# A change to a kernel

A Trainium2 kernel in raw Bass. Each change is traced through the code before it is run; then its result is given, and at the end why.

## The inputs

From the reference program:

~~~python
D_MODEL = 1024
BATCH = 1
SEQ = 1024
DEPTH = 2
GRID_W = 64
CTX_LEN = 256
N_EVEN = (DEPTH + 1) // 2
N_ODD = DEPTH // 2
MOD_CHUNKS = 6
EPS = 1e-6
CHUNK = 128
GMLP_GROUP_W = 128
D_GMLP = D_MODEL // 2
GMLP_GROUPS = D_GMLP // GMLP_GROUP_W
FOURIER_GROUP_W = 128
D_FOURIER = D_MODEL // 2
FOURIER_GROUPS = D_FOURIER // FOURIER_GROUP_W
EVEN_IN = 2 * D_GMLP + D_FOURIER
EVEN_MIX = D_GMLP + D_FOURIER
HEAD_DIM = 64
N_HEADS = (D_MODEL // 2) // HEAD_DIM
N_KV_HEADS = 2
Q_PER_KV = N_HEADS // N_KV_HEADS
WINDOW = 128
ATT_BLOCK = 128
AXIS_DIM = HEAD_DIM // 2
ROPE_BASE = 10000.0
D_CONV = D_MODEL // 2
CONV_WIDTH = 3
Q_W = N_HEADS * HEAD_DIM
KV_W = N_KV_HEADS * HEAD_DIM
ODD_SPLITS = (Q_W, Q_W + KV_W, Q_W + 2 * KV_W, Q_W + 2 * KV_W + D_CONV, Q_W + 2 * KV_W + 2 * D_CONV)
ODD_IN = Q_W + 2 * KV_W + 3 * D_CONV
ODD_MIX = Q_W + D_CONV
N_EXPERTS = 64
TOP_K = 6
D_EXPERT = 256
D_SHARED = 256
ROUTED_SCALE = 2.5
EXPERT_BLOCK = 128
_drawn_inputs = setup_inputs
def setup_inputs(seed: int = 0) -> dict:
    key = jax.random.key(seed)
    k = jax.random.split(key, 26)
    d = D_MODEL
    def nrm(kk, shape, scale):
        return jax.random.normal(kk, shape, jnp.float32) * scale
    return {
        "x": nrm(k[0], (BATCH, SEQ, d), 1.0),
        "c": nrm(k[1], (BATCH, d), 1.0),
        "ctx": nrm(k[2], (BATCH, CTX_LEN, d), 1.0),
        "c_ctx": nrm(k[3], (d,), 1.0),
        "ada_w": nrm(k[4], (DEPTH, d, MOD_CHUNKS * d), 0.01),
        "ada_b": nrm(k[5], (DEPTH, MOD_CHUNKS * d), 0.02),
        "norm1_g": 1.0 + nrm(k[6], (DEPTH, d), 0.02),
        "norm2_g": 1.0 + nrm(k[7], (DEPTH, d), 0.02),
        "ev_w_in": nrm(k[8], (N_EVEN, d, EVEN_IN), d ** -0.5),
        "ev_w_s": nrm(k[9], (N_EVEN, GMLP_GROUPS, CHUNK, CHUNK), CHUNK ** -0.5),
        "ev_b_s": 1.0 + nrm(k[10], (N_EVEN, GMLP_GROUPS, CHUNK), 0.02),
        "ev_w_out": nrm(k[11], (N_EVEN, EVEN_MIX, d), EVEN_MIX ** -0.5),
        "od_w_in": nrm(k[12], (N_ODD, d, ODD_IN), d ** -0.5),
        "od_q_norm_g": 1.0 + nrm(k[13], (N_ODD, HEAD_DIM), 0.02),
        "od_k_norm_g": 1.0 + nrm(k[14], (N_ODD, HEAD_DIM), 0.02),
        "od_sink": nrm(k[15], (N_ODD, N_HEADS), 0.5),
        "od_conv_w": nrm(k[16], (N_ODD, CONV_WIDTH, D_CONV), CONV_WIDTH ** -0.5),
        "od_w_out": nrm(k[17], (N_ODD, ODD_MIX, d), ODD_MIX ** -0.5),
        "router_w": nrm(k[18], (DEPTH, d, N_EXPERTS), d ** -0.5),
        "router_b": nrm(k[19], (DEPTH, N_EXPERTS), 0.01),
        "exp_w_gate": nrm(k[20], (DEPTH, N_EXPERTS, d, D_EXPERT), d ** -0.5),
        "exp_w_up": nrm(k[21], (DEPTH, N_EXPERTS, d, D_EXPERT), d ** -0.5),
        "exp_w_down": nrm(k[22], (DEPTH, N_EXPERTS, D_EXPERT, d), D_EXPERT ** -0.5),
        "sh_w_gate": nrm(k[23], (DEPTH, d, D_SHARED), d ** -0.5),
        "sh_w_up": nrm(k[24], (DEPTH, d, D_SHARED), d ** -0.5),
        "sh_w_down": nrm(k[25], (DEPTH, D_SHARED, d), D_SHARED ** -0.5),
    }
def setup_inputs(seed=0):
    import zlib
    import numpy as np
    out = dict(_drawn_inputs(seed))
    spreads = {}
    factors = {'ctx': 4.28,
     'c_ctx': 2.861,
     'norm1_g': 3.633,
     'ev_b_s': 5.468,
     'od_q_norm_g': 49.982,
     'od_k_norm_g': 48.606,
     'od_sink': 8.0,
     'norm2_g': 3.302}
    for name, (base, spread) in spreads.items():
        noise = np.random.default_rng([zlib.crc32(name.encode()), seed]).standard_normal(out[name].shape)
        drawn = base * np.exp(spread * noise) if base else spread * noise
        out[name] = __import__('jax').numpy.asarray(drawn.astype(out[name].dtype))
    for name, factor in factors.items():
        out[name] = (out[name] * factor).astype(out[name].dtype)
    return out
~~~

## The kernel

This version passes the check below. Parts that the changes do not touch are left out, as marked.

~~~python
from contextlib import ExitStack
import numpy as np
import concourse.bass as bass
from concourse import mybir
F32, BF16, I32, U32 = mybir.dt.float32, mybir.dt.bfloat16, mybir.dt.int32, mybir.dt.uint32
ALU = mybir.AluOpType
ACT = mybir.ActivationFunctionType
AX = mybir.AxisListType
ds = bass.ds
P = 128
D = 1024
KT = D // P
SEQ, CTX = 1024, 256
LT, CT = SEQ // P, CTX // P
NT = LT + CT
TOK = SEQ + CTX
# ... lines 17 to 19 left out
HEADS, KVH, DH = 8, 2, 64
QW, KVW = HEADS * DH, KVH * DH
ODD_IN = QW + 2 * KVW + 3 * HALF
ROPE = DH // 4
NE, TOPK, DE = 64, 6, 256
SCALE_ROUTED = 2.5
# ... lines 26 to 32 left out
UNIT = P // 2
HALF_Y = TOK
NBLK = blocks_bound(TOK)
TABLE = NBLK + 4
# ... lines 37 to 44 left out
class Machine:
    def __init__(self, nc, ctx, io):
        self.nc, self.ctx, self.io, self.sems = nc, ctx, io, {}
        def sb(name, shape, dt=F32):
            return ctx.enter_context(nc.sbuf_tensor(name, shape, dt))
        self.ht = sb("ht", [P, KT * TOK])
        self.arena = sb("arena", [P, W_COLS + KT * TOK])
        self.w = self.arena[:, 0:W_COLS]
        self.mx = self.arena[:, W_COLS:W_COLS + KT * TOK]
        self.bc = sb("bc", [P, 4 * D])
        self.gt = sb("gt", [P, 2 * D])
        self.st = sb("st", [P, 2 * D])
        self.kv = sb("kv", [P, NT * 2 * KVW])
        self.ident = sb("ident", [P, P])
        self.ones = sb("ones", [P, P], BF16)
        self.before = sb("before", [P, P], BF16)
        self.iota_e = sb("iota_e", [P, NE])
        self.iota_unit = sb("iota_unit", [P, 2])
        self.iota_rank = sb("iota_rank", [P, 2])
        self.band = sb("band", [P, 3 * P])
# ... lines 65 to 71 stand in the diff
        self.regs = self.kv[0:1, 1024:1024 + 4 * P + 2].bitcast(I32)
        self.ps = ctx.enter_context(nc.psum_tensor("ps", [P, 8 * BANK], F32))
# ... lines 74 to 77 left out
        self.h2 = dram("h2", [TOK, D])
# ... lines 79 to 82 left out
    def sem(self, name):
        if name not in self.sems:
            self.sems[name] = self.ctx.enter_context(self.nc.semaphore(name))
# ... lines 86 to 94 left out
def settle(eng, sem):
    eng.sem_inc(sem)
def bcast(row, parts=P):
# ... lines 98 to 103 stand in the diff
        self.mine = []
    def signals(self, stage, names):
        return [self.own(f"{stage}_{name}") for name in names.split()]
# ... lines 107 to 115 left out
    def dve(self, dve):
        pass
    def pe(self, pe):
        pass
class Setup(Stage):
    def __init__(self, m):
        super().__init__(m)
        self.made, self.loaded = self.signals("setup", "made loaded")
    def sync(self, sp):
        m, io = self.m, self.m.io
# ... lines 126 to 153 left out
class Modulation(Stage):
# ... lines 155 to 157 left out
    COLS = MOD // GROUPS
    def __init__(self, m, layer):
        super().__init__(m)
        self.product, self.rows, self.ready, self.stored = self.signals("mod", "product rows ready stored")
        self.layer = layer
        self.slab = [self.own(f"weights_part{i}") for i in range(self.RING)]
# ... lines 164 to 167 left out
        m, io, L = self.m, self.m.io, self.layer
# ... lines 169 to 186 left out
        m, te = self.m, self.nc.tensor
# ... lines 188 to 195 left out
    def dve(self, dve):
        m, v = self.m, self.nc.vector
        row = m.ht[:, 0:self.COLS]
        dve.wait_ge(self.rows, 16 * 2 * self.GROUPS)
        dve.wait_ge(self.product, KT)
        v.tensor_tensor(row, m.ps[:, 0:self.COLS], m.mx[:, 0:self.COLS], ALU.add)
        dve.drain()
        for g in range(self.GROUPS):
            c = slice(2 * BANK, 3 * BANK) if g % 2 == 0 else slice(0, BANK)
            part = row[32 * g:32 * g + 32, c]
            last = v.scalar_tensor_tensor(part, part, 1.0, m.mx[32 * g:32 * g + 32, self.COLS:self.COLS + BANK],
                                          ALU.add, ALU.mult)
        last.then_inc(self.ready, 1)
class NormIn(Stage):
    def __init__(self, m, layer):
        super().__init__(m)
        self.mods, self.x_new, self.squared, self.varied, self.rooted = self.signals("norm", "mods x_new squared varied rooted")
        self.hready, self.transposed, self.hta, self.htd = self.signals("norm", "hready transposed hta htd")
        self.rows, self.rows_out = self.signals("in", "rows rows_out")
        self.layer = layer
        self.xl = [self.own(f"in_x{i}") for i in range(2)]
        self.xs = [self.own(f"in_xs{i}") for i in range(2)]
        self.wl = self.own(f"in_w")
        if layer == 0:
            self.win, self.cols, self.tiles = EVEN_IN, [(HALF, HALF)], range(NT)
        else:
            self.win, self.cols, self.tiles = ODD_IN, [(0, QW), (QW, 2 * KVW)], range(NT)
# ... lines 223 to 237 left out
        m, io, L = self.m, self.m.io, self.layer
        win = io["ev_w_in" if L == 0 else "od_w_in"][0].rearrange("(p k) n -> p k n", k=KT)
        for i, (row, seg) in enumerate(((0, 1), (0, 0), (1, 1), (1, 0))):
# ... lines 241 to 339 left out
        m, te = self.m, self.nc.tensor
# ... lines 341 to 364 left out
        last = te.transpose(m.ps[:, bank * BANK + k * P:bank * BANK + (k + 1) * P], by_slab[:, k, :], m.ident[:, :])
# ... lines 366 to 368 left out
    def __init__(self, m):
        super().__init__(m)
        self.ws, self.wst, self.wst_sb, self.gelu_v, self.stats = self.signals("mix", "ws wst wst_sb gelu_v stats")
        self.std, self.vn, self.product, self.done, self.spatial = self.signals("mix", "std vn product done spatial")
        self.gated, self.bias, self.zero, self.zeroed = self.signals("mix", "gated bias zero zeroed")
    def sync(self, sp):
        m, io = self.m, self.m.io
# ... lines 376 to 394 left out
        m, te = self.m, self.nc.tensor
# ... lines 396 to 420 left out
        for q, (_, slab, c0, n) in enumerate(self.chunks()):
# ... lines 422 to 454 left out
        bias = m.st[:, 0:512].rearrange("p (g n) -> p g n", g=4)
# ... lines 456 to 464 left out
    def __init__(self, m, out):
        super().__init__(m)
        self.out = out
        self.channel_in = self.own("mix_channel_in")
        self.tables, self.channel, self.spread_a, self.spread_d, self.cosine = self.signals("mix", "tables channel spread_a spread_d cosine")
        self.sine, self.sin_sb, self.folded, self.ctx_sum, self.ctx_out = self.signals("mix", "sine sin_sb folded ctx_sum ctx_out")
    def sync(self, sp):
        m, io = self.m, self.m.io
# ... lines 473 to 481 left out
        m, te = self.m, self.nc.tensor
# ... lines 483 to 512 left out
        small = m.w[:, 8704:8704 + CT * 512].rearrange("p (t s n) -> p t s n", t=CT, s=2)
# ... lines 514 to 534 left out
    def dve(self, dve):
        m, v, H = self.m, self.nc.vector, self.H
        for t in range(NT):
            dve.wait_ge(self.channel, t + 1)
            v.tensor_copy(self.spectrum(t)[:, 512:1024], m.bank(2 * (t % 2) + 1)).then_inc(self.spread_d, 1)
        for g in range(4):
            out = m.mx[:, (4 + g) * TOK:(4 + g) * TOK + SEQ]
            cosines, sines = m.bank(3 * (g % 2)), m.st[:, (g % 2) * 512:(g % 2 + 1) * 512]
            dve.wait_ge(self.cosine, g + 1)
            dve.wait_ge(self.sin_sb, g + 1)
            v.tensor_tensor(out[:, 0:H], cosines, sines, ALU.subtract)
            v.tensor_copy(out[:, H:H + 1], m.bank(3 * (g % 2) + 2, 1))
            v.tensor_tensor(out[:, SEQ - 1:H:-1], cosines[:, 1:H], sines[:, 1:H], ALU.add).then_inc(self.folded, 1)
# ... lines 548 to 553 left out
    def __init__(self, m, own, layer):
        self.m, self.nc, self.layer = m, m.nc, layer
        self.product, self.rows, self.passed, self.evacuated = (own(f"side_{x}") for x in ("product", "rows", "passed", "evacuated"))
        self.ready, self.stored = own("side_ready"), own("side_stored")
        self.chunk = [own(f"side_chunk{i}") for i in range(self.RING)]
# ... lines 559 to 566 left out
        m, io, L, g = self.m, self.m.io, self.layer, self.nc.gpsimd
        bias = io["ada_b"][L].rearrange("(q g n) -> g q n", q=3, g=4)
# ... lines 569 to 589 left out
        m, te = self.m, self.nc.tensor
# ... lines 591 to 609 left out
        last = v.scalar_tensor_tensor(part[half, :], part[half, :], 1.0, self.gain()[half, :], ALU.add, ALU.mult)
        if q == 2:
            last.then_inc(self.ready, 1)
class MixOut(Stage):
    def __init__(self, m, layer, tiles):
        super().__init__(m)
        self.mods, self.x_new, self.squared, self.varied, self.rooted = self.signals("norm", "mods x_new squared varied rooted")
        self.hready, self.transposed, self.hta, self.htd = self.signals("norm", "hready transposed hta htd")
        self.wl, self.product, self.gated_y, self.logit, self.logit_out = self.signals("out", "wl product gated_y logit logit_out")
        self.layer, self.tiles = layer, tiles
        self.wout_at, self.hrow_at = self.W_OUT[layer], self.W_HROW[layer]
        self.router_at, self.junk_at = self.wout_at + KT * D, self.hrow_at + 2 * D
        self.xl = [self.own(f"out_x{i}") for i in range(2)]
# ... lines 623 to 625 left out
        self.shared_w = m.sem("route_shared_w")
    def logit_bank(self, t):
        c = 6 * BANK + (t % 2) * NE
        return self.m.ps[:, c:c + NE]
# ... lines 630 to 641 left out
    def load_weights(self, sp):
        m, io, L = self.m, self.m.io, self.layer
# ... lines 644 to 654 left out
    def prefetch_shared(self, sp):
        m, io, L = self.m, self.m.io, self.layer
        for part in expert_parts(m, SHARED_AT[L], io["sh_w_gate"][L], io["sh_w_up"][L], io["sh_w_down"][L]):
            sp.dma_start(*part).then_inc(self.shared_w, 16)
    def sync(self, sp):
        m, io, L = self.m, self.m.io, self.layer
        for i, (row, seg) in enumerate(((0, 4), (0, 3), (1, 4), (1, 3))):
            sp.dma_start(m.bc[:, i * D:(i + 1) * D],
                         bcast(m.modrow[L, row, seg * D:(seg + 1) * D])).then_inc(self.mods, 16)
# ... lines 664 to 669 stand in the diff
                tok = slice(t * P, (t + 1) * P)
# ... lines 671 to 692 left out
    def act(self, act):
        m, a = self.m, self.nc.scalar
        n = self.tiles
        for t in range(n + 2):
# ... lines 697 to 703 left out
            if 1 <= t <= n:
                u = t - 1
                act.wait_ge(self.transposed, u + 1)
                a.copy(self.ht_part(u, 0), m.bank(4).rearrange("p (k n) -> p k n", k=4)).then_inc(self.hta, 1)
# ... lines 708 to 722 stand in the diff
                        self.side.take(dve, q)
            if t < n:
                c = 0 if t < LT else 1
                dve.wait_ge(self.product, t + 1)
# ... lines 727 to 742 left out
                v.tensor_tensor(self.hrow(t), self.hrow(t), m.bc[:, (2 * c + 1) * D:(2 * c + 2) * D],
                                ALU.add).then_inc(self.hready, 1)
            if t >= 1:
# ... lines 746 to 751 stand in the diff
        pe.wait_ge(self.wl, 64 if self.layer else 32)
# ... lines 753 to 783 left out
class OddProjections(Stage):
# ... lines 785 to 790 left out
    def __init__(self, m):
        super().__init__(m)
        self.tables, self.means, self.std, self.product, self.gin_out = self.signals("mix", "tables means std product gin_out")
        self.z_out, self.out_done = self.signals("mix", "z_out out_done")
    def sync(self, sp):
        m, io = self.m, self.m.io
# ... lines 797 to 813 left out
        m, te = self.m, self.nc.tensor
# ... lines 815 to 926 left out
class Attention(Stage):
    UNITS = LT * HEADS // KVH
# ... lines 929 to 943 left out
        self.pt_d, self.product, self.r_made, self.r_sb, self.o_out = self.signals("mix", "pt_d product r_made r_sb o_out")
# ... lines 945 to 978 left out
    def small(self, i, n):
        o = self.SMALL_AT + (i % 4) * 10 + 2 * n
        return self.m.ht[:, o:o + 2]
# ... lines 982 to 984 left out
        m, io = self.m, self.m.io
# ... lines 986 to 998 left out
        m, te = self.m, self.nc.tensor
# ... lines 1000 to 1004 left out
        def score(i):
            t, j = divmod(i, 4)
            n, first = self.band_width(t), self.key_tiles(t)[0]
            lhs = [self.qt(t)[h * DH:(h + 1) * DH, j, :] for h in range(KVH)]
            for h in range(KVH):
                te.matmul(m.bank(h, n), lhs[h], self.kt(h, first, n), start=True, stop=True)
            for h in range(KVH):
                last = te.matmul(m.bank(2 + h, CTX), lhs[h], self.kt(h, LT, CTX), start=True, stop=True)
            last.then_inc(self.scored, 1)
# ... lines 1014 to 1125 left out
    def dve(self, dve):
# ... lines 1127 to 1132 left out
        mask = m.band[:, :]
# ... lines 1134 to 1139 left out
        for s in range(self.UNITS + 2):
            t, j = divmod(s, 4)
            if s < self.UNITS:
                n = self.band_width(t)
                at = P if t == 0 else 0
# ... lines 1145 to 1165 left out
            if s >= 2:
                i = s - 2
                if len(self.groups[i]) == 3:
                    dve.wait_ge(self.turned, self.upto[i])
                    if i // 4 >= 2:
                        dve.wait_ge(self.product, i // 4 - 1)
                    self.take_group(v.tensor_copy, i, 2).then_inc(self.pt_d, 1)
                if j == 3 and t >= 1:
# ... lines 1174 to 1191 stand in the diff
        self.scattered = m.sem(f"route_scattered_{layer}")
        self.layer, self.n, self.experts = layer, tiles, experts
    def gt(self, at, n):
        return self.m.gt[:, at:at + n]
    def table_rows(self):
# ... lines 1197 to 1209 stand in the diff
        sp.wait_ge(self.expert_out, 64)
        sp.dma_start(m.regs[0:1, 0:4 * P], m.block_expert.rearrange("c b -> (c b)").unsqueeze(0)).then_inc(self.regs_in, 16)
        sp.wait_ge(self.regs_in, 16)
# ... lines 1213 to 1221 left out
    def multiply(self, engine, t):
        st = self.m.st
        return engine.tensor_tensor(st[:, D + 512:D + 768], st[:, D:D + 256], st[:, D + 256:D + 512], ALU.mult)
    def pool(self, pool):
# ... lines 1226 to 1228 left out
        ent = self.gt(self.ENT, n * TOPK * 2).bitcast(I32).rearrange("p (i c) -> p i c", c=2)
# ... lines 1230 to 1232 left out
        for t in range(self.ON_POOL):
            pool.wait_ge(self.silu_done, 2 * t + 2)
            if t:
                pool.wait_ge(self.h_t, t)
            self.multiply(g, t).then_inc(self.h_made, 1)
        pool.wait_ge(self.default_stored, 16)
        pool.wait_ge(self.placed, 1)
# ... lines 1240 to 1245 stand in the diff
        m, te, n = self.m, self.nc.tensor, self.n
        w = m.arena[:, SHARED_AT[self.layer]:SHARED_AT[self.layer] + SLOT]
        def turn_h(t):
            pe.wait_ge(self.h_made, t + 1)
# ... lines 1250 to 1252 left out
        def down(t):
# ... lines 1254 to 1258 left out
        for t in range(n):
# ... lines 1260 to 1264 left out
            if t:
                down(t - 1)
            if t == 1:
                self.ranks(pe)
        turn_h(n - 1)
# ... lines 1270 to 1287 stand in the diff
                act.wait_ge(self.down, t)
            a.copy(m.st[:, D + 768:D + 1024], m.bank(2, 256)).then_inc(self.ht_sb, 1)
        def y_out(t):
# ... lines 1291 to 1297 stand in the diff
        for t in range(n):
            if t:
                h_out(t - 1)
            act.wait_ge(self.gate_up, t + 1)
            if t:
                act.wait_ge(self.h_made, t)
            a.activation(m.st[:, D:D + 256], m.bank(t % 2)[:, 0:256], ACT.Silu).then_inc(self.silu_done, 1)
            a.copy(m.st[:, D + 256:D + 512], m.bank(t % 2)[:, 256:512]).then_inc(self.silu_done, 1)
# ... lines 1306 to 1365 stand in the diff
        pad, pend, pstart = self.gt(self.PAD, NE), self.gt(self.PEND, NE), self.gt(self.PSTART, NE)
        filled, incl = self.gt(self.FILLED, NE), self.gt(self.INCL, NE)
        v.tensor_scalar(cnt, counts, float(UNIT - 1), None, ALU.add)
# ... lines 1369 to 1373 left out
        v.tensor_scalar(filled, pad, 0.0, None, ALU.is_gt)
        v.tensor_tensor_scan(pend, self.gt(self.ONES, NE), pad, 0.0, ALU.mult, ALU.add)
        dve.drain()
# ... lines 1377 to 1388 stand in the diff
        v.tensor_scalar(blk, dest, 7, None, ALU.logical_shift_right)
        dve.drain()
        v.tensor_copy(row, blk)
        dve.drain()
# ... lines 1393 to 1402 stand in the diff
        units, as_int = self.gt(self.UNITS, 4), self.gt(self.UNITS_I, 4).bitcast(I32)
        last, ends = self.gt(self.LASTRANK, 1), self.gt(self.LASTRANK + 1, 2).bitcast(I32)
        for i in range(2):
            v.tensor_scalar(below[i], pend, m.iota_unit[:, i:i + 1], None, ALU.is_le)
# ... lines 1407 to 1418 left out
        v.tensor_scalar(units[:, 2:3], units[:, 2:3], float(NE - 1), None, ALU.min)
        v.tensor_scalar(units[:, 3:4], units[:, 3:4], float(UNIT), None, ALU.add)
# ... lines 1421 to 1427 stand in the diff
    cut = lambda o, k: m.arena[:, ds(at + o, n)].rearrange("p (k n) -> p k n", k=k)
    return [(cut(0, KT), gate.rearrange("(p k) n -> p k n", k=KT)),
            (cut(n, KT), up.rearrange("(p k) n -> p k n", k=KT)),
            (cut(2 * n, 2), down.rearrange("(p k) n -> p k n", k=2))]
def gate_up_product(te, bank, tile, w):
    both = w.rearrange("p (h k n) -> p k h n", h=2, k=KT)
    for k in range(KT):
        last = te.matmul(bank.rearrange("p (h n) -> p h n", h=2), tile(k), both[:, k], start=(k == 0), stop=(k == KT - 1))
# ... lines 1436 to 1438 left out
def down_product(te, m, h_t, w, bank):
    down = w.rearrange("p (k n) -> p k n", k=2)
# ... lines 1441 to 1445 left out
class Experts(Stage):
    def __init__(self, m, layer, tiles):
        super().__init__(m)
        self.index, self.x_t, self.gate_up = self.signals("moe", "index x_t gate_up")
        self.silu_done, self.h_made, self.h_t, self.ht_sb, self.down = self.signals("moe", "silu_done h_made h_t ht_sb down")
        self.y_d, self.y_free, self.pool_settled = self.signals("moe", "y_d y_free pool_settled")
        self.held_gu, self.held_d = self.signals("moe", "held_gu held_d")
        self.layer, self.nblk = layer, blocks_bound(tiles * P)
        self.w_gu = [self.own(f"moe_w{i}") for i in range(RING)]
        self.w_down = [self.own(f"weights_part{i}") for i in range(RING)]
        self.xl = [m.sem(f"moe_rows{i}_{layer}") for i in range(2)]
        self.added = m.sem(f"moe_added_{layer}")
    def weights(self, e, slot):
        io, L = self.m.io, self.layer
        return expert_parts(self.m, self.at(slot), *(
            io[f"exp_w_{s}"][L, ds(e, 1)].rearrange("o r n -> (o r) n") for s in ("gate", "up", "down")))
    def at(self, rank):
        return ((rank + FIRST_SLOT[self.layer]) % RING) * SLOT
# ... lines 1464 to 1473 left out
    def rank(self, eng, unit, b):
        return eng.value_load(self.m.regs[0:1, ds(unit * P + b, 1)], min_val=0, max_val=NE - 1)
    def loaded(self, eng, rank, sems, count):
        for slot in range(RING):
            eng.wait_ge(sems[slot], ((rank + (RING - slot)) // RING) * count + 1)
    def held(self, parity):
        return self.m.ht[:, parity * 2 * KT * DE:(parity + 1) * 2 * KT * DE]
# ... lines 1481 to 1494 left out
    def sync(self, sp):
# ... lines 1496 to 1527 left out
        for slot in range(RING):
            loads = (NE - slot + RING - 1) // RING
            sp.wait_ge(self.w_gu[slot], 32 * loads + 1)
            sp.wait_ge(self.w_down[slot], 16 * loads + 1)
    def rows(self, parity):
# ... lines 1533 to 1551 stand in the diff
            pool.sem_inc(self.y_free)
            settle(pool, self.pool_settled)
            g.indirect_dma_start(out=m.y[self.layer], out_offset=bass.IndirectOffsetOnAxis(ap=m.index[:, at:at + 1], axis=0),
# ... lines 1555 to 1565 stand in the diff
        pool.wait_ge(self.index, final + 5)
        scatter(final, 2, 10)
        pool.wait_ge(self.added, 16 * final + 16)
        for parity in range(2):
            pool.wait_ge(self.xl[parity], ((final + (5 - parity)) // 2) * 64)
        settle(pool, self.pool_settled)
    def pe(self, pe):
        m, te = self.m, self.nc.tensor
# ... lines 1574 to 1582 left out
        def down(b, rank):
# ... lines 1584 to 1587 left out
            ring = m.arena[:, ds(w + 2 * KT * DE, 2 * D)].rearrange("p (k n) -> p k n", k=2)
            held = self.held_down().rearrange("p (k n) -> p k n", k=2)
# ... lines 1590 to 1596 left out
        def body(b, parity, first):
            if not first:
                turn_h(b - 1)
            rank = self.rank(pe, 0, b)
# ... lines 1601 to 1603 left out
            ring = m.arena[:, ds(w, 2 * KT * DE)].rearrange("p (h k n) -> p k h n", h=2, k=KT)
            held = self.held(parity).rearrange("p (h k n) -> p k h n", h=2, k=KT)
# ... lines 1606 to 1610 left out
            last.then_inc(self.gate_up, 1)
            if not first:
                down(b - 1, self.rank(pe, 0, b - 1))
        final = self.blocks(pe, body)
        turn_h(final)
# ... lines 1616 to 1621 stand in the diff
            act.wait_ge(self.h_t, b + 1)
            act.wait_ge(self.down, b + 1)
            a.copy(m.st[:, D + 512:D + 768], m.bank(3, 256)).then_inc(self.ht_sb, 1)
        def hold_down(b):
            rank = self.rank(act, 1, b)
# ... lines 1627 to 1640 stand in the diff
                hold_down(b - 1)
# ... lines 1642 to 1686 stand in the diff
            if not first:
                y_out(b - 1, 1 - parity)
        final = self.blocks(dve, body)
        v.tensor_copy(m.index[:, 10:11], m.rows_of[:, ds(final + 4, 1), 4:5].rearrange("p b c -> p (b c)")).then_inc(self.index, 1)
        y_out(final, 2, True)
class Output(Stage):
    ON_POOL = (2, 5, 7)
    def __init__(self, m):
        super().__init__(m)
        self.scaled_d, self.scaled_p, self.ready_d, self.ready_p = self.signals("final", "scaled_d scaled_p ready_d ready_p")
        self.out_done = self.own("final_out")
        self.yl = [self.own(f"final_y{t}") for t in range(LT)]
        self.gl = self.own("final_gate")
# ... lines 1700 to 1705 left out
    def gate(self):
# ... lines 1707 to 1734 left out
    def dve(self, dve):
        m, v = self.m, self.nc.vector
        dve.wait_ge(self.gl, 16)
        for i, t in enumerate(x for x in range(LT) if x not in self.ON_POOL):
            dve.wait_ge(self.yl[t], 48)
            v.tensor_tensor(self.y(t), self.y(t), self.y2(t), ALU.add).then_inc(self.scaled_d, 1)
            dve.wait_ge(self.scaled_d, 2 * i + 1)
            v.tensor_tensor(self.y(t), self.y(t), self.gate(), ALU.mult).then_inc(self.scaled_d, 1)
            dve.wait_ge(self.scaled_d, 2 * i + 2)
            v.tensor_tensor(self.x(t), self.x(t), self.y(t), ALU.add).then_inc(self.ready_d, 1)
def build(nc, io, upto=99):
# ... lines 1746 to 1748 left out
        experts = [Experts(m, 0, NT), Experts(m, 1, LT)]
# ... lines 1750 to 1799 left out
    small = (np.stack([c, -s], 1) / np.sqrt(CTX * n)).reshape(CT, P, 2 * CTX).transpose(1, 0, 2).reshape(P, -1)
# ... lines 1801 to 1811 left out
def kernel(**inputs):
# ... lines 1813 to 1817 left out
    io = {name: nc.dram_tensor(name, a.shape, mybir.dt.from_np(a.dtype), kind="ExternalInput").ap()
          for name, a in arrays.items()}
    io["out"] = nc.dram_tensor("out", (1, SEQ, D), F32, kind="ExternalOutput").ap()
    build(nc, io)
    return run_bass_kernel_spmd(nc, [arrays], core_ids=[0]).results[0]["out"]
~~~

## The check

Each version is built for the chip and then run in the instruction-level simulator with its race detector on. The run must end, and the outputs must be finite and agree with the reference within bounds. A version can fail by a data race, a semaphore race, a deadlock, NaN or inf, wrong values, a read of memory that it has not written, or a refusal by the build. The simulator fills memory that was never written with NaN and refuses most reads of bytes that still belong to an earlier tile.

## Change 1, to the kernel above

~~~diff
--- before.py
+++ after.py
@@ -65,7 +65,7 @@
         self.cond = sb("cond", [P, KT, 32])
         self.ss = sb("ss", [P, NT])
         self.rstd = sb("rstd", [P, NT])
-        self.logits = self.kv[:, 0:NT * NE].rearrange("p (t e) -> p t e", e=NE)
+        self.choice = Choice(self)
         self.slots = sb("slots", [P, TABLE, 2], I32)
         self.index = self.kv[:, NT * NE:NT * NE + 12].bitcast(I32)
         self.rows_of = self.kv[:, 1552:1552 + 5 * TABLE].bitcast(I32).rearrange("p (b c) -> p b c", c=5)
@@ -98,6 +98,58 @@
     return row.partition_broadcast(parts)
 def along(ap, axis, shape):
     return ap.unsqueeze(axis).broadcast_to(shape)
+class Choice:
+    BIAS, MX8, IX8, IXF, GATE, SUM = 0, 64, 144, 224, 284, 344
+    def __init__(self, m):
+        self.m = m
+        self.slab = m.mx.rearrange("p (k t n) -> p k t n", k=KT, n=P)
+    def small(self, at, n):
+        return self.m.kv[:, at:at + n]
+    def score(self, t):
+        return self.slab[:, 3, t, 0:NE]
+    def biased(self, t):
+        return self.slab[:, 3, t, NE:2 * NE]
+    def mask(self, t):
+        return self.slab[:, 3, t, NE:NE + NE // 2].bitcast(BF16)
+    def place(self, tiles):
+        return self.slab[:, 4, 0:tiles, 0:NE]
+    def gates(self, n):
+        return self.small(self.GATE, n)
+    def of_tile(self, v, t):
+        m, slab = self.m, self.slab
+        pairs = lambda k: slab[:, k:k + TOPK // 2, t, :].rearrange("p k (h e) -> p k h e", h=2)
+        over = lambda row: row.unsqueeze(1).unsqueeze(1).broadcast_to([P, TOPK // 2, 2, NE])
+        mx8, ix8 = self.small(self.MX8 + 8 * t, 8), self.small(self.IX8 + 8 * t, 8).bitcast(U32)
+        ixf, gate = self.small(self.IXF + TOPK * t, TOPK), self.small(self.GATE + TOPK * t, TOPK)
+        total = self.small(self.SUM + t, 1)
+        v.tensor_tensor(self.biased(t), self.score(t), self.small(self.BIAS, NE), ALU.add)
+        v.drain()
+        v.max(mx8, self.biased(t))
+        v.drain()
+        v.max_index(ix8, mx8, self.biased(t))
+        v.drain()
+        v.tensor_copy(ixf, ix8[:, 0:TOPK])
+        v.drain()
+        v.tensor_tensor(pairs(0), over(m.iota_e[:, :]),
+                        ixf.rearrange("p (k h) -> p k h", h=2).unsqueeze(3).broadcast_to([P, TOPK // 2, 2, NE]), ALU.is_equal)
+        v.drain()
+        both = slab[:, 4, t, :]
+        v.tensor_tensor(both, slab[:, 0, t, :], slab[:, 1, t, :], ALU.add)
+        v.tensor_tensor(pairs(5), pairs(0), over(self.score(t)), ALU.mult)
+        v.drain()
+        v.tensor_tensor(both, both, slab[:, 2, t, :], ALU.add)
+        v.tensor_reduce(gate.rearrange("p (k h) -> p k h", h=2), pairs(5), AX.X, ALU.add)
+        v.drain()
+        mask = v.tensor_tensor(self.mask(t), both[:, 0:NE], both[:, NE:2 * NE], ALU.add)
+        v.tensor_reduce(total, gate, AX.X, ALU.add)
+        v.drain()
+        v.tensor_scalar(total, total, 1e-20, None, ALU.add)
+        v.drain()
+        v.reciprocal(total, total)
+        v.drain()
+        v.tensor_scalar(gate, gate, total, None, ALU.mult)
+        v.drain()
+        return mask
 class Stage:
     def __init__(self, m):
         self.m, self.nc = m, m.nc
@@ -664,6 +716,7 @@
         for row in range(2):
             sp.dma_start(m.gt[:, row * D:(row + 1) * D],
                          bcast(m.modrow[L, row, 2 * D:3 * D])).then_inc(self.mods, 16)
+        sp.dma_start(m.choice.small(m.choice.BIAS, NE), bcast(io["router_b"][L])).then_inc(self.mods, 16)
         n = self.tiles
         for t in range(n + 1):
             if t < n:
@@ -708,15 +761,18 @@
             if t >= 2:
                 u = t - 2
                 act.wait_ge(self.logit, u + 1)
-                a.copy(m.logits[:, u, :], self.logit_bank(u)).then_inc(self.logit_out, 1)
+                a.activation(m.choice.score(u), self.logit_bank(u), ACT.Sigmoid).then_inc(self.logit_out, 1)
     def ht_part(self, t, half):
         m = self.m
         return m.ht[:, half * 4 * TOK:(half + 1) * 4 * TOK].rearrange("p (k n) -> p k n", k=4)[:, :, t * P:(t + 1) * P]
     def dve(self, dve):
         m, v = self.m, self.nc.vector
         n = self.tiles
-        dve.wait_ge(self.mods, 96)
+        dve.wait_ge(self.mods, 112)
         for t in range(n + 1):
+            if t >= 3:
+                dve.wait_ge(self.logit_out, t - 2)
+                m.choice.of_tile(v, t - 3)
             if self.side:
                 for q in range(3):
                     if t == 3 * (q + 1):
@@ -746,6 +802,8 @@
                 u = t - 1
                 dve.wait_ge(self.transposed, u + 1)
                 v.tensor_copy(self.ht_part(u, 1), m.bank(5).rearrange("p (k n) -> p k n", k=4)).then_inc(self.htd, 1)
+        dve.wait_ge(self.logit_out, n - 1)
+        m.choice.of_tile(v, n - 2)
     def pe(self, pe):
         m, te = self.m, self.nc.tensor
         n = self.tiles
@@ -1174,18 +1232,17 @@
                     o_out(t - 1)
         o_out(LT - 1)
 class Route(Stage):
-    BIAS, MX8, IX8, IXF, GK, GS, DK, CNT, PAD, PEND, PSTART, EB, ENT = (
-        0, 64, 144, 224, 284, 344, 354, 414, 478, 542, 606, 670, 680)
+    GK, DK, CNT, PAD, PEND, PSTART, EB, ENT = (
+        284, 354, 414, 478, 542, 606, 670, 680)
     ONES = 800
     JUNK = 864
-    SIG, SEL, OH, PR, MASKF, MASKB = 0, 640, 1280, 5120, 8960, 9600
     DROW, DBLK = 930, 990
     FILLED, INCL, LE, UNITS, UNITS_I, LASTRANK = 1056, 1120, 1184, 1440, 1444, 1448
     ON_POOL = 3
     def __init__(self, m, layer, tiles, experts):
         super().__init__(m)
-        self.shared_w, self.bias, self.gate_up, self.silu_done, self.h_made = self.signals("route", "shared_w bias gate_up silu_done h_made")
-        self.h_t, self.ht_sb, self.down, self.y_sb, self.sig = self.signals("route", "h_t ht_sb down y_sb sig")
+        self.shared_w, self.tabled, self.gate_up, self.silu_done, self.h_made = self.signals("route", "shared_w tabled gate_up silu_done h_made")
+        self.h_t, self.ht_sb, self.down, self.y_sb = self.signals("route", "h_t ht_sb down y_sb")
         self.mask, self.ranked, self.default_made, self.default_stored, self.placed = self.signals("route", "mask ranked default_made default_stored placed")
         self.table, self.expert_out, self.regs_in = self.signals("route", "table expert_out regs_in")
         self.ys = [self.own(f"route_y{i}") for i in range(2)]
@@ -1197,13 +1254,12 @@
         return self.m.slot_table.rearrange("(p b) c -> p (b c)", b=TABLE)
     def sync(self, sp):
         m, io, L, n = self.m, self.m.io, self.layer, self.n
-        sp.dma_start(self.gt(self.BIAS, NE), bcast(io["router_b"][L])).then_inc(self.bias, 16)
         sp.wait_ge(self.default_made, 1)
         sp.dma_start(self.table_rows(), m.slots[:, :, :].rearrange("p b c -> p (b c)")).then_inc(self.default_stored, 16)
         for slot in range(RING):
             sp.sem_inc(self.experts.w_gu[slot])
             sp.sem_inc(self.experts.w_down[slot])
-        sp.wait_ge(self.placed, 1)
+        sp.wait_ge(self.tabled, 1)
         for c in range(4):
             sp.dma_start(m.block_expert[c:c + 1, :].rearrange("o b -> b o"),
                          self.gt(self.UNITS_I + c, 1).bitcast(I32)).then_inc(self.expert_out, 16)
@@ -1240,6 +1296,7 @@
         for i in range(n * TOPK):
             g.indirect_dma_start(out=m.slot_table, out_offset=bass.IndirectOffsetOnAxis(
                 ap=self.gt(self.DK + i, 1).bitcast(I32), axis=0), in_=ent[:, i, :], in_offset=None).then_inc(self.scattered, 16)
+        self.experts.first_rows(pool)
     def h_tile(self, t):
         return lambda k: self.m.ht[:, k * TOK + t * P:k * TOK + (t + 1) * P]
     def pe(self, pe):
@@ -1270,18 +1327,15 @@
         down(n - 1)
     def ranks(self, pe):
         m, te, n = self.m, self.nc.tensor, self.n
-        mask = m.mx[:, self.MASKB:self.MASKB + n * NE // 2].bitcast(BF16)
         pe.wait_ge(self.mask, 1)
         for t in range(n + 1):
             out = m.ps[:, 6 * BANK + t * NE:6 * BANK + (t + 1) * NE]
             for u in range(min(t + 1, n)):
-                last = te.matmul(out, m.before[:, :] if u == t else m.ones[:, :], mask[:, u * NE:(u + 1) * NE],
+                last = te.matmul(out, m.before[:, :] if u == t else m.ones[:, :], m.choice.mask(u),
                                  start=(u == 0), stop=(u == min(t, n - 1)))
         last.then_inc(self.ranked, 1)
     def act(self, act):
         m, a, n = self.m, self.nc.scalar, self.n
-        a.activation(m.mx[:, self.SIG:self.SIG + n * NE], m.logits[:, 0:n, :].rearrange("p t e -> p (t e)"),
-                     ACT.Sigmoid).then_inc(self.sig, 1)
         def h_out(t):
             act.wait_ge(self.h_t, t + 1)
             if t:
@@ -1291,7 +1345,7 @@
             act.wait_ge(self.down, t + 1)
             if t >= 2:
                 act.wait_ge(self.ys[t % 2], 16 * (t // 2))
-            y = m.bc[:, (t % 2) * D:(t % 2 + 1) * D]
+            y = m.bc[:, 3 * D:4 * D] if t % 2 else m.st[:, 0:D]
             a.copy(y, m.ps[:, 3 * BANK:5 * BANK]).then_inc(self.y_sb, 1)
             act.wait_ge(self.y_sb, t + 1)
             act.dma_start(m.y[self.layer][t * P:(t + 1) * P, :], y).then_inc(self.ys[t % 2], 16)
@@ -1306,60 +1360,17 @@
             if t:
                 y_out(t - 1)
         h_out(n - 1)
+        act.wait_ge(self.regs_in, 16)
+        self.experts.hold(act, 0, 0)
         y_out(n - 1)
     def dve(self, dve):
         m, v, n = self.m, self.nc.vector, self.n
         N = n * TOPK
-        mx = lambda at, k: m.mx[:, at:at + k]
+        c = m.choice
+        c.of_tile(v, n - 1).then_inc(self.mask, 1)
         dve.wait_ge(self.default_made, 1)
-        dve.wait_ge(self.sig, 1)
-        dve.wait_ge(self.bias, 16)
-        v.tensor_tensor(mx(self.SEL, n * NE).rearrange("p (t e) -> p t e", e=NE),
-                        mx(self.SIG, n * NE).rearrange("p (t e) -> p t e", e=NE),
-                        along(self.gt(self.BIAS, NE), 1, [P, n, NE]), ALU.add)
-        dve.drain()
-        for t in range(n):
-            v.max(self.gt(self.MX8 + 8 * t, 8), mx(self.SEL + t * NE, NE))
-        dve.drain()
-        for t in range(n):
-            v.max_index(self.gt(self.IX8 + 8 * t, 8).bitcast(U32), self.gt(self.MX8 + 8 * t, 8), mx(self.SEL + t * NE, NE))
-        dve.drain()
-        v.tensor_copy(self.gt(self.IXF, N).rearrange("p (t k) -> p t k", k=TOPK),
-                      self.gt(self.IX8, 8 * n).bitcast(U32).rearrange("p (t k) -> p t k", k=8)[:, :, 0:TOPK])
-        dve.drain()
-        onehot = mx(self.OH, N * NE).rearrange("p (i e) -> p i e", e=NE)
-        product = mx(self.PR, N * NE).rearrange("p (i e) -> p i e", e=NE)
-        v.tensor_tensor(onehot, along(m.iota_e[:, :], 1, [P, N, NE]), along(self.gt(self.IXF, N), 2, [P, N, NE]), ALU.is_equal)
-        dve.drain()
-        maskf = mx(self.MASKF, n * NE)
-        chosen = mx(self.OH, N * NE).rearrange("p (t k e) -> p t k e", k=TOPK, e=NE)
-        sums = mx(self.PR, N * NE // 2).rearrange("p (t k e) -> p t k e", k=TOPK // 2, e=NE)
-        v.tensor_tensor(sums, chosen[:, :, 0:3, :], chosen[:, :, 3:6, :], ALU.add)
-        dve.drain()
-        maskf = maskf.rearrange("p (t e) -> p t e", e=NE)
-        v.tensor_tensor(maskf, sums[:, :, 0, :], sums[:, :, 1, :], ALU.add)
-        dve.drain()
-        v.tensor_tensor(mx(self.MASKB, n * NE // 2).bitcast(BF16).rearrange("p (t e) -> p t e", e=NE), maskf,
-                        sums[:, :, 2, :], ALU.add).then_inc(self.mask, 1)
-        dve.drain()
-        def picked(table, at):
-            v.tensor_tensor(product.rearrange("p (t k) e -> p t k e", k=TOPK), onehot.rearrange("p (t k) e -> p t k e", k=TOPK),
-                            table.rearrange("p (t e) -> p t e", e=NE).unsqueeze(2).broadcast_to([P, n, TOPK, NE]), ALU.mult)
-            dve.drain()
-            v.tensor_reduce(self.gt(at, N), product, AX.X, ALU.add)
-            dve.drain()
-        picked(mx(self.SIG, n * NE), self.GK)
-        gk = self.gt(self.GK, N).rearrange("p (t k) -> p t k", k=TOPK)
-        v.tensor_reduce(self.gt(self.GS, n), gk, AX.X, ALU.add)
-        dve.drain()
-        v.tensor_scalar(self.gt(self.GS, n), self.gt(self.GS, n), 1e-20, None, ALU.add)
-        dve.drain()
-        v.reciprocal(self.gt(self.GS, n), self.gt(self.GS, n))
-        dve.drain()
-        v.tensor_tensor(gk, gk, along(self.gt(self.GS, n), 2, [P, n, TOPK]), ALU.mult)
-        dve.drain()
         ent = self.gt(self.ENT, N * 2).rearrange("p (i c) -> p i c", c=2)
-        v.tensor_scalar(ent[:, :, 1], self.gt(self.GK, N), SCALE_ROUTED, None, ALU.mult)
+        v.tensor_scalar(ent[:, :, 1], c.gates(N), SCALE_ROUTED, None, ALU.mult)
         dve.wait_ge(self.ranked, 1)
         counts = m.ps[:, 6 * BANK + n * NE:6 * BANK + (n + 1) * NE]
         cnt = self.gt(self.CNT, NE).bitcast(I32)
@@ -1377,12 +1388,18 @@
         v.tensor_tensor_scan(incl, self.gt(self.ONES, NE), filled, 0.0, ALU.mult, ALU.add)
         v.tensor_tensor(pstart, pend, pad, ALU.subtract)
         dve.drain()
-        v.tensor_tensor(mx(self.SEL, n * NE).rearrange("p (t e) -> p t e", e=NE),
+        v.tensor_tensor(c.place(n),
                         m.ps[:, 6 * BANK:6 * BANK + n * NE].rearrange("p (t e) -> p t e", e=NE),
                         along(pstart, 1, [P, n, NE]), ALU.add)
         dve.drain()
-        self.pass_tables(dve, pad, pend, filled, incl)
-        picked(mx(self.SEL, n * NE), self.GK)
+        pairs = lambda k: c.slab[:, k, 0:n, :].rearrange("p t (h e) -> p t h e", h=2)
+        for k in range(TOPK // 2):
+            v.tensor_tensor(pairs(5 + k), pairs(k), c.place(n).unsqueeze(2).broadcast_to([P, n, 2, NE]), ALU.mult)
+        dve.drain()
+        at = self.gt(self.GK, N).rearrange("p (t k) -> p t k", k=TOPK)
+        for k in range(TOPK // 2):
+            v.tensor_reduce(at[:, :, 2 * k:2 * k + 2], pairs(5 + k), AX.X, ALU.add)
+        dve.drain()
         dest, row, blk = self.gt(self.DK, N).bitcast(I32), self.gt(self.DROW, N), self.gt(self.DBLK, N).bitcast(I32)
         v.tensor_copy(dest, self.gt(self.GK, N))
         dve.drain()
@@ -1393,10 +1410,13 @@
         v.tensor_scalar(row, row, float(1 - P * TABLE), None, ALU.mult)
         dve.drain()
         v.scalar_tensor_tensor(dest, self.gt(self.GK, N), float(TABLE), row, ALU.mult, ALU.add).then_inc(self.placed, 1)
+        self.pass_tables(dve, pad, pend, filled, incl)
         for t in range(self.ON_POOL, n):
             dve.wait_ge(self.silu_done, 2 * t + 2)
             dve.wait_ge(self.h_t, t)
             self.multiply(v, t).then_inc(self.h_made, 1)
+        dve.wait_ge(self.table, 16)
+        self.experts.first_lists(dve)
     def pass_tables(self, dve, pad, pend, filled, incl):
         m, v = self.m, self.nc.vector
         below = [self.gt(self.LE + i * NE, NE) for i in range(4)]
@@ -1421,7 +1441,7 @@
         dve.drain()
         v.tensor_copy(as_int, units)
         dve.drain()
-        v.tensor_scalar(as_int[:, 3:4], as_int[:, 3:4], 7, None, ALU.logical_shift_right)
+        v.tensor_scalar(as_int[:, 3:4], as_int[:, 3:4], 7, None, ALU.logical_shift_right).then_inc(self.tabled, 1)
         dve.drain()
 def expert_parts(m, at, gate, up, down):
     n = KT * DE
@@ -1533,19 +1553,23 @@
         return self.m.bc[:, parity * D:(parity + 1) * D]
     def rows_t(self, parity):
         return self.m.bc[:, (2 + parity) * D:(3 + parity) * D]
+    def fetch(self, pool, b, parity):
+        m, g = self.m, self.nc.gpsimd
+        h2 = m.h2.rearrange("t (a n) -> (t a) n", a=4)
+        pool.wait_ge(self.index, b + 1)
+        if not isinstance(b, int) or b >= 2:
+            pool.wait_ge(self.x_t, b - 1)
+        settle(pool, self.pool_settled)
+        for c in range(4):
+            at = 5 * parity + c
+            g.indirect_dma_start(out=self.rows(parity)[:, c * 256:(c + 1) * 256], out_offset=None, in_=h2,
+                                 in_offset=bass.IndirectOffsetOnAxis(ap=m.index[:, at:at + 1], axis=0),
+                                 bounds_check=4 * TOK - 1, oob_is_err=False).then_inc(self.xl[parity], 16)
+    def first_rows(self, pool):
+        self.fetch(pool, 0, 0)
+        self.fetch(pool, 1, 1)
     def pool(self, pool):
         m, g = self.m, self.nc.gpsimd
-        h2 = m.h2.rearrange("t (a n) -> (t a) n", a=4)
-        def fetch(b, parity):
-            pool.wait_ge(self.index, b + 1)
-            if not isinstance(b, int) or b >= 2:
-                pool.wait_ge(self.x_t, b - 1)
-            settle(pool, self.pool_settled)
-            for c in range(4):
-                at = 5 * parity + c
-                g.indirect_dma_start(out=self.rows(parity)[:, c * 256:(c + 1) * 256], out_offset=None, in_=h2,
-                                     in_offset=bass.IndirectOffsetOnAxis(ap=m.index[:, at:at + 1], axis=0),
-                                     bounds_check=4 * TOK - 1, oob_is_err=False).then_inc(self.xl[parity], 16)
         def scatter(b, tile, at):
             pool.wait_ge(self.y_d, b + 1)
             wait_some(pool, self.added, 16 * b)
@@ -1555,11 +1579,9 @@
                                  in_=self.y_tile(tile), in_offset=None, compute_op=ALU.add,
                                  bounds_check=2 * HALF_Y - 1, oob_is_err=False).then_inc(self.added, 16)
         pool.sem_inc(self.y_free)
-        fetch(0, 0)
-        fetch(1, 1)
-        fetch(2, 0)
+        self.fetch(pool, 2, 0)
         def body(b, parity, first):
-            fetch(b + 3, 1 - parity)
+            self.fetch(pool, b + 3, 1 - parity)
             if not first:
                 scatter(b - 1, 1 - parity, 5 * (1 - parity) + 4)
         final = self.blocks(pool, body)
@@ -1616,6 +1638,14 @@
         down(final, self.rank(pe, 0, final))
     def gate(self, b):
         return self.m.slots[:, ds(b, 1), 1:2].rearrange("p b c -> p (b c)").bitcast(F32)
+    def hold(self, act, b, parity):
+        m, a = self.m, self.nc.scalar
+        rank = self.rank(act, 1, b)
+        self.loaded(act, rank, self.w_gu, 32)
+        halves = lambda w: w.rearrange("p (h k n) -> p k h n", h=2, k=2)
+        ring, held = halves(m.arena[:, ds(self.at(rank), 2 * KT * DE)]), halves(self.held(parity))
+        for k in range(2):
+            a.copy(held[:, k], ring[:, k]).then_inc(self.held_gu, 1)
     def act(self, act):
         m, a = self.m, self.nc.scalar
         def h_out(b):
@@ -1627,14 +1657,6 @@
             self.loaded(act, rank, self.w_down, 16)
             act.wait_ge(self.down, b + 1)
             a.copy(self.held_down(), m.arena[:, ds(self.at(rank) + 2 * KT * DE, 2 * D)]).then_inc(self.held_d, 1)
-        def hold(b, parity):
-            rank = self.rank(act, 1, b)
-            self.loaded(act, rank, self.w_gu, 32)
-            halves = lambda w: w.rearrange("p (h k n) -> p k h n", h=2, k=2)
-            ring, held = halves(m.arena[:, ds(self.at(rank), 2 * KT * DE)]), halves(self.held(parity))
-            for k in range(2):
-                a.copy(held[:, k], ring[:, k]).then_inc(self.held_gu, 1)
-        hold(0, 0)
         def body(b, parity, first):
             if not first:
                 h_out(b - 1)
@@ -1642,45 +1664,48 @@
             act.wait_ge(self.gate_up, b + 1)
             wait_some(act, self.h_made, b)
             a.activation(m.st[:, D:D + 256], m.bank(0)[:, 0:256], ACT.Silu).then_inc(self.silu_done, 1)
-            hold(b + 1, 1 - parity)
+            self.hold(act, b + 1, 1 - parity)
         final = self.blocks(act, body)
         h_out(final)
         hold_down(final)
-    def dve(self, dve):
+    def turn_rows(self, dve, b, parity):
+        dve.wait_ge(self.xl[parity], 32 * (b - parity) + 64)
+        self.nc.vector.transpose(self.rows_t(parity).rearrange("p (k c j) -> p c k j", k=KT, c=4),
+                                 self.rows(parity).rearrange("p (c i k) -> p c k i", c=4, k=KT)).then_inc(self.x_t, 1)
+    def next_index(self, b, parity):
+        m = self.m
+        self.nc.vector.tensor_copy(m.index[:, 5 * parity:5 * parity + 5],
+                                   m.rows_of[:, ds(b, 1), :].rearrange("p b c -> p (b c)")).then_inc(self.index, 1)
+    def first_lists(self, dve):
         m, v = self.m, self.nc.vector
-        def turn_rows(b, parity):
-            dve.wait_ge(self.xl[parity], 32 * (b - parity) + 64)
-            v.transpose(self.rows_t(parity).rearrange("p (k c j) -> p c k j", k=KT, c=4),
-                        self.rows(parity).rearrange("p (c i k) -> p c k i", c=4, k=KT)).then_inc(self.x_t, 1)
         def lists(blocks):
             for a in range(4):
                 for c in range(4):
                     v.tensor_scalar(m.rows_of[32 * a:32 * a + 32, blocks, c], m.slots[32 * c:32 * c + 32, blocks, 0],
                                     2, a, ALU.logical_shift_left, ALU.bitwise_or)
-        def index(b, parity):
-            v.tensor_copy(m.index[:, 5 * parity:5 * parity + 5],
-                          m.rows_of[:, ds(b, 1), :].rearrange("p b c -> p (b c)")).then_inc(self.index, 1)
+        v.memset(m.rows_of[:, 0:4, 4:5], 0)
+        lists(slice(0, 4))
+        dve.drain()
+        self.next_index(0, 0)
+        self.next_index(1, 1)
+        v.tensor_copy(m.rows_of[0:UNIT, 4:TABLE, 4], m.slots[0:UNIT, 0:TABLE - 4, 0])
+        v.tensor_scalar(m.rows_of[UNIT:P, 4:TABLE, 4], m.slots[UNIT:P, 0:TABLE - 4, 0], HALF_Y, None, ALU.add)
+        lists(slice(4, TABLE))
+        dve.drain()
+        self.turn_rows(dve, 0, 0)
+    def dve(self, dve):
+        m, v = self.m, self.nc.vector
         def y_out(b, tile, last=False):
             dve.wait_ge(self.down, b + 2)
             if not last:
                 dve.wait_ge(self.y_free, b + 1)
             v.tensor_scalar(self.y_tile(tile), m.ps[:, 4 * BANK:6 * BANK], self.gate(b), None, ALU.mult).then_inc(self.y_d, 1)
-        v.memset(m.rows_of[:, 0:4, 4:5], 0)
-        lists(slice(0, 4))
-        dve.drain()
-        index(0, 0)
-        index(1, 1)
-        v.tensor_copy(m.rows_of[0:UNIT, 4:TABLE, 4], m.slots[0:UNIT, 0:TABLE - 4, 0])
-        v.tensor_scalar(m.rows_of[UNIT:P, 4:TABLE, 4], m.slots[UNIT:P, 0:TABLE - 4, 0], HALF_Y, None, ALU.add)
-        lists(slice(4, TABLE))
-        dve.drain()
-        turn_rows(0, 0)
-        index(2, 0)
+        self.next_index(2, 0)
         def body(b, parity, first):
             wait_some(dve, self.gate_up, b)
-            turn_rows(b + 1, 1 - parity)
+            self.turn_rows(dve, b + 1, 1 - parity)
             wait_some(dve, self.y_free, b)
-            index(b + 3, 1 - parity)
+            self.next_index(b + 3, 1 - parity)
             dve.wait_ge(self.silu_done, b + 1)
             wait_some(dve, self.h_t, b)
             v.tensor_tensor(m.st[:, D + 256:D + 512], m.st[:, D:D + 256], m.bank(0)[:, 256:512], ALU.mult).then_inc(self.h_made, 1)
~~~

### Trace

1. Hunks in order.
- `Machine`: `m.logits` goes; `Choice` has kv 0..354 and a view `slab` of `m.mx`, [P, 8, 10, 128].
- `Choice.of_tile`: one tile's top-k, one-hots, mask and gates.
- `MixOut`: bias DMA to kv 0:64 on `mods` (96 to 112); ACT writes Sigmoid into `score(u)`; DVE runs `of_tile` for tiles 0..n-2.
- `Route`: `tabled` replaces `placed` for sync; `bias` and `sig` go; the pool tail gets `first_rows`; `ranks` uses `choice.mask`; y buffers become st 0:D and bc 3D:4D; ACT gets `hold(act, 0, 0)`; DVE gets `of_tile(n-1)`, a new product, and `first_lists` at its end.
- `Experts`: `fetch`, `hold`, `turn_rows`, `next_index` become methods; the first calls leave this stage.

2. Tile coverage, n = 10. The loop runs t = 0..10; `if t >= 3` gives tiles 0..7. The tail waits `logit_out` 9 and does tile 8; Route does tile 9. For n = 8: 0..5, 6, 7. ACT runs `range(n + 2)`, so scores 0..n-1 exist. Every tile is made once.

3. Can `logit_out` close a cycle in MixOut? At t = 3 DVE waits `logit_out` 1, given by ACT in its iteration 2. ACT there first waits `transposed` 2 (tile 1), which needs `hready` of tile 1, from DVE iteration 1. The logit of tile 0 needs `htd` 1, also DVE iteration 1. ACT's left-out normalisation work in iteration 2 concerns tile 2, which DVE handles in iteration 2. At t = 10 the same lag holds for tile 7, and the tail waits for work whose DVE parts are all issued. No printed wait points forward.

4. Is `mx` still needed when overwritten? `score(u)` is written after `act.wait_ge(self.logit, u + 1)`, and the logit of tile u comes after its product, the reader of token tile u of `mx`. `of_tile(u)` touches only index t = u in slabs 0..7, after `logit_out`. The dve writer in the Fourier stage lays `mx` out as `(4 + g) * TOK` plus token, which agrees with `(k t n)`. The product's own lines are left out; the suspicion closes as far as the layout is printed.

5. `of_tile` hazards. Slabs 0..2 are one-hots, 3 is score and biased, 4 is `both`, 5..7 products; KT = 8, so `slab[:, 5:8]` is in range. `mask(t)` covers columns 64..95, the bytes of `biased(t)`, whose last reader is `max_index`, with drains between. The pair `both = s0 + s1` and `pairs(5)` write different slabs; `both += s2` follows a drain, and the mask another. `total` is reduced after the gate drain, then add, reciprocal and scale each follow a drain. The Trainium skill's page on VectorE warns that a same-engine read-after-write needs more than the pipeline's own flush; here each dependent pair has an explicit `v.drain()`.

6. Legality. `pairs(0)` is [P, 3, 2, 64], three free dims; the removed `picked` used [P, n, 6, 64], also three. All operands of `of_tile` and of the new product start at partition 0, so two SBUF inputs share a quadrant. `place` takes one PSUM operand. The mask is an fp32 sum of 0/1 into bf16, as before. Nothing here is refused by a stated rule.

7. Index order. `ixf` splits as `(k h)`, so choice 2k+h has its one-hot in slab k, half h. The gate reduce writes `(k h)`; Route writes `at[:, :, 2 * k:2 * k + 2]` from `pairs(5 + k)`. Entry t*6 + 2k + h agrees for gate and destination, so values match the old order.

8. kv areas: Choice ends at 354, index is 640..651, regs 1024..1537 on partition 0, rows_of from 1552. Disjoint. The bias lands at 0:64 with `mods`; DVE waits 112 = 7 x 16 before anything. Another `mods` waiter would be in left-out lines; the new DMA is issued last on sp, and none is printed.

9. `mask` semaphore: `of_tile(n-1)` returns the mask instruction, and `.then_inc(self.mask, 1)` sits on it. Masks 0..n-2 come from MixOut. The old Route read `m.logits` with no wait, so stage ends order DVE's earlier writes for PE.

10. `tabled`: sync reads UNITS_I..+3. The increment is on the final shift of `as_int[:, 3:4]`; the copy filling the rest is drained first. `pass_tables` now overlaps the pool scatters, which read DK (354..414) and ENT (680..800); the printed writes are LE 1184..1440 and units from 1440. Disjoint. `mx` reads end before `placed`, which precedes `tabled` on DVE, so sync's later loads into the arena follow them too.

11. Does `first_lists` / `first_rows` deadlock? DVE finishes its multiplies, waits `table` 16, then gives `index` 1 and 2. Pool issues all scatters before `fetch(0)`, which waits `index` 1. Sync's table load (left out) depends on `scattered`, already issued. DVE's `turn_rows(0, 0)` waits `xl[0]` 64 = 4 x 16 from `fetch(0)`. `fetch(1)` needs only `index` 2, and the `x_t` wait is skipped for b < 2. The chain is acyclic. Per-DMA counts are complete: only `fetch(0)` increments `xl[0]` until `x_t` reaches 1, as `fetch(2)` waits `x_t` 1.

12. Buffers of the early gather. `fetch` writes bc 0:2D and `turn_rows(0, 0)` bc 2D:3D. The y tiles are now st 0:D and bc 3D:4D, so neither collides; the printed silu, multiply and h copies use st D:2D. Rows out of bounds keep the modulation rows, which the mods DMAs wrote, so they are finite. `h2` is now first read in Route rather than Experts; the wait for its stores is in left-out MixOut lines.

13. `hold(act, 0, 0)` in Route writes ht 0:4096, from which PE reads `h_tile`. ACT passed `act.wait_ge(self.gate_up, n)` in the last loop trip, so all readers are done. `regs_in` 16 covers the value load. It waits `w_gu` 33 for the slot of rank 0; the `+1` is sync's `sem_inc`. If loads were issued only in `Experts.sync` this would hang at the stage end. The issuing lines (1213-1221, 1464-1473) are left out; Route's increments of `w_gu`, `FIRST_SLOT` and the shared slot indicate loading from Route, but do not prove it.

14. Would a clear wipe Experts' `index`, `x_t`, `held_gu` given in Route? They are `own` semaphores like `w_gu`, which the passing Route already incremented for Experts. A clear at Experts' entry would have broken that version, so it does not happen there.

15. Counts in Experts continue: index 3 from `next_index(2, 0)`, `held_gu` 2 from block 0, `x_t` 1. `next_index(2, 0)` rewrites columns 0:5 after `turn_rows(0, 0)` saw `fetch(0)` complete.

16. Weighing: no printed line yields a fault. The riskiest new access is the copy into `held(0)` over `ht` in Route, closed by `act.wait_ge(self.gate_up, t + 1)` at t = n-1; the residual doubt is where expert loads and the `h2` waits stand. The forecast is a pass.

Verdict before the run: it passes the check (chance of passing: 76 in 100).

### Result

The version passed the check.

## Why change 1 passed

A near version failed with a data race:

~~~text
RaceCondition: Single-core race (core 0)
READ(kv) without proper synchronization with prior op WRITE(kv) that updates route_regs_in to 16, but this READ only waited on route_regs_in >= 0. The prior op is SDMA packets on HWDGE queue of SP (qSPDynamicHW) engines 0 (#110 on engine 0).
Prior Instruction I-336 :  SP DMACopy wait:S[route_expert_out]>=64 out=[dt.int32@kv_set+1024:[[2560, 1], [1, 512]]] in=[dt.int32@block_expert_set:[[512, 1], [1, 512]]] queue=qSPDynamicHW mode=Copy oob_is_err=True cce_op=AluOpType.bypass single_packet=False ant_dge_precooked=True  update:S[route_regs_in]+=16
[cut]
~~~

From that version to this one:

~~~diff
--- before.py
+++ after.py
@@ -1361,4 +1361,5 @@
                 y_out(t - 1)
         h_out(n - 1)
+        act.wait_ge(self.regs_in, 16)
         self.experts.hold(act, 0, 0)
         y_out(n - 1)
~~~

The delicate move is `self.experts.hold(act, 0, 0)`, which change 1 brings from Experts into Route. It runs `rank = self.rank(act, 1, b)`, a `value_load` from `m.regs`, a view of `kv`. SP fills those bytes by DMA within Route: `sp.dma_start(m.regs[0:1, 0:4 * P], ...).then_inc(self.regs_in, 16)`. SP's own `sp.wait_ge(self.regs_in, 16)` holds only SP. ACT is ordered by the added `act.wait_ge(self.regs_in, 16)`, just before `hold`.

The near version lacks only that line. Its message names the write, I-336 on SP, 512 int32 at `kv_set+1024`, and says the read "only waited on route_regs_in >= 0". The reader is not named; since the one differing line is on ACT directly before `hold`, it is likely the `value_load` for block 0, unit 1 (element 128 of those 512).

Before the change, `hold(0, 0)` opened the Experts stage, after Route.

The deciding rule comes from the message: a read of bytes that a DMA writes needs proper synchronization with that DMA, here by a wait covering the DMA's semaphore update. The Trainium skill's page on DMA agrees: only the full 16 means that the data has landed.

The copy's other hazard, overwriting `ht`, is closed by `act.wait_ge(self.gate_up, t + 1)` at the last trip.

The trace in hindsight. The forecast was right. Step 13 decided it: "`regs_in` 16 covers the value load" is exactly the line the near version lacks, though step 16 ranked the overwrite of `ht` as riskiest instead.

Step 13 is false in "It waits `w_gu` 33 for the slot of rank 0". `hold` reads `self.rank(act, 1, b)`, the run-time rank of unit 1 of block 0, which no printed line fixes at 0. With rank 0 only slot 0 needs 33; with rank 1, and RING above 1, slots 0 and 1 both do.

Step 9 draws an unsupported inference in "so stage ends order DVE's earlier writes for PE". The old `m.logits` were written by ACT in MixOut and read by ACT in Route, so that read shows nothing about DVE and PE. The masks of tiles 0..n-2 are covered by `mask` in any case: its increment sits on a later DVE instruction, after drains, and PE waits for it.

Left-out lines carried parts of steps 3, 4, 8, 11, 12 and 13. The pass settles, for this simulator run, the doubts about where expert loads are issued, the `h2` waits and the layout of `mx`. Chip behaviour: not run.

To carry over. When a register load moves into the stage whose DMA writes its bytes, check that the loading engine waits for that DMA's full semaphore count, itself or through a signal or barrier that follows another engine's wait for it; a wait on the issuing engine alone does not order the reader.
